# A change to a kernel

A Trainium2 kernel in raw Bass. Each change is traced through the code before it is run; then its result is given, and at the end why.

## The inputs

From the reference program:

~~~python
D_MODEL = 1024
BATCH = 1
SEQ = 256
DEPTH = 1
CONV_CH = 512
CONV_WIDTH = 31
N_HEADS = 8
HEAD_DIM = 64
ATTN_W = N_HEADS * HEAD_DIM
MOBA_BLOCK = 256
MOBA_TOPK = 3
Q_CHUNK = 128
N_EXPERTS = 32
TOP_K = 4
D_FF = D_MODEL
SWIGLU_LIMIT = 7.0
SWIGLU_ALPHA = 1.702
MOE_ROWS = 256
N_IN = 2 * CONV_CH + 3 * ATTN_W + 2 * D_MODEL
EPS = 1e-6
kernel_name = "hybrid_conformer_moba_moe_block"
_drawn_inputs = setup_inputs
def setup_inputs(seed: int = 0) -> dict:
    key = jax.random.key(seed)
    ks = jax.random.split(key, 20)
    L, D, C, A, E, F = DEPTH, D_MODEL, CONV_CH, ATTN_W, N_EXPERTS, D_FF
    n = jax.random.normal
    f32 = jnp.float32
    return {
        "x": n(ks[0], (BATCH, SEQ, D), f32),
        "norm1_g": 1.0 + 0.01 * n(ks[1], (L, D), f32),
        "w_in": n(ks[2], (L, D, N_IN), f32) * D ** -0.5,
        "b_gates": 0.01 * n(ks[3], (L, 2 * D), f32),
        "conv_dw": n(ks[4], (L, CONV_WIDTH, C), f32) * CONV_WIDTH ** -0.5,
        "conv_dw_b": 0.01 * n(ks[5], (L, C), f32),
        "conv_ln_g": 1.0 + 0.01 * n(ks[6], (L, C), f32),
        "conv_ln_b": 0.01 * n(ks[7], (L, C), f32),
        "w_conv_out": n(ks[8], (L, C, D), f32) * C ** -0.5,
        "q_norm_g": 1.0 + 0.01 * n(ks[9], (L, HEAD_DIM), f32),
        "k_norm_g": 1.0 + 0.01 * n(ks[10], (L, HEAD_DIM), f32),
        "w_attn_out": n(ks[11], (L, A, D), f32) * A ** -0.5,
        "w_out": n(ks[12], (L, D, D), f32) * D ** -0.5,
        "norm2_g": 1.0 + 0.01 * n(ks[13], (L, D), f32),
        "w_router": n(ks[14], (L, D, E), f32) * D ** -0.5,
        "b_router": 0.01 * n(ks[15], (L, E), f32),
        "w_up_gate": n(ks[16], (L, E, D, 2 * F), f32) * D ** -0.5,
        "b_up_gate": 0.01 * n(ks[17], (L, E, 2 * F), f32),
        "w_down": n(ks[18], (L, E, F, D), f32) * F ** -0.5,
        "b_down": 0.01 * n(ks[19], (L, E, D), f32),
    }
def setup_inputs(seed=0):
    import zlib
    import numpy as np
    out = dict(_drawn_inputs(seed))
    spreads = {}
    factors = {'norm1_g': 2.987,
     'b_gates': 8.0,
     'conv_dw_b': 8.72,
     'conv_ln_g': 68.217,
     'conv_ln_b': 76.35,
     'q_norm_g': 22.674,
     'k_norm_g': 8.0,
     'b_router': 10.332,
     'b_up_gate': 25.768,
     'b_down': 95.153,
     'norm2_g': 12.052}
    for name, (base, spread) in spreads.items():
        noise = np.random.default_rng([zlib.crc32(name.encode()), seed]).standard_normal(out[name].shape)
        drawn = base * np.exp(spread * noise) if base else spread * noise
        out[name] = __import__('jax').numpy.asarray(drawn.astype(out[name].dtype))
    for name, factor in factors.items():
        out[name] = (out[name] * factor).astype(out[name].dtype)
    return out
~~~

## The kernel

This version passes the check below. Parts that the changes do not touch are left out, as marked.

~~~python
import concourse.bass as bass
from concourse import mybir
from contextlib import ExitStack
F32 = mybir.dt.float32
F32R = mybir.dt.float32r
I32 = mybir.dt.int32
U32 = mybir.dt.uint32
ALU = mybir.AluOpType
ACT = mybir.ActivationFunctionType
AX = mybir.AxisListType
P = 128
T = 256
MT = T // P
D = 1024
KD = D // P
CC = 512
KC = CC // P
TAPS = 31
WARM = 13
HEADS = 8
HD = 64
E = 32
TOPK = 4
FF = 1024
# ... lines 25 to 31 left out
ITEMS = TOPK * T // SLOTS + E
# ... lines 33 to 37 left out
UPS = 2
DOWNS = 1
# ... lines 40 to 44 left out
def hybrid_block(nc, x, norm1_g, w_in, b_gates, conv_dw, conv_dw_b, conv_ln_g, conv_ln_b, w_conv_out,
                 q_norm_g, k_norm_g, w_attn_out, w_out, norm2_g, w_router, b_router,
                 w_up_gate, b_up_gate, w_down, b_down, out):
    ctx = ExitStack()
    with ctx:
# ... lines 50 to 56 left out
        UP_EVEN, EVEN_AT = sb_placed("up_even", KD * 2 * FF)
        UP_ODD, ODD_AT = sb_placed("up_odd", KD * 2 * FF)
        DOWN_EVEN, DOWN_AT = sb_placed("down_even", KD * D)
        DOWN_ODD, ODD_DOWN_AT = sb_placed("down_odd", KD * D)
        up = [r[:, :].rearrange("p (k n) -> p k n", k=KD) for r in (UP_EVEN, UP_ODD)]
        down = [r[:, :].rearrange("p (k n) -> p k n", k=KD) for r in (DOWN_EVEN, DOWN_ODD)]
        REG_U, REG_E = DOWN_ODD[:, 0:2048], DOWN_ODD[:, 4096:8192]
        E_AT = ODD_DOWN_AT + 4 * 4096
        REG_H = sb("reg_h", [P, 2048])
        REG_M = sb("reg_m", [P, 1280])
        REG_R = sb("reg_r", [P, 1152])
        slots = [REG_E, DOWN_EVEN[:, 0:4096], DOWN_EVEN[:, 4096:8192]]
# ... lines 69 to 80 left out
        ao_r = [part(n, ODD_AT, 4096 + 1024 * i, 1024)[:, :].rearrange("p (k t) -> p k t", k=KC)
                for i, n in enumerate(("ao_hi", "ao_lo"))]
        def tmp(at, n, **kw):
            v = UP_ODD[:, at:at + n]
            return v.rearrange("p (a b) -> p a b", **kw) if kw else v
        gates = tmp(0, 4096, a=16)
        xg = tmp(0, 2048, a=KD)
        squares = tmp(0, 1024)
        x_squares = tmp(2048, 1024)
        qn = tmp(2048, 1024, a=MT)
        kn = tmp(3072, 1024, a=MT)
        aT = tmp(4096, 1024, a=KC)
        cv = tmp(6144, 1024, a=KC)
        xc = tmp(7168, 1024, a=KC)
# ... lines 95 to 102 stand in the diff
        prod = REG_R[:, 0:512].rearrange("p (a b) -> p a b", a=2)
        hx = REG_H[:, :].rearrange("p (m d) -> p m d", m=MT)
        uT = REG_U.rearrange("p (k t) -> p k t", k=KD)
        mixT = uT
        def features(m):
            return hx[:, m, :].rearrange("t (f k) -> t k f", k=KD)
# ... lines 109 to 120 stand in the diff
        actT = REG_R[:, 896:1152].rearrange("p (r s) -> p r s", r=KD)
        XT = REG_R[:, 0:KD * SLOTS].rearrange("p (k s) -> p k s", k=KD)
        hot = REG_R[:, 512:512 + MT * SLOTS].rearrange("p (m s) -> p m s", m=MT)
        hotg = REG_R[:, 640:896].rearrange("p (m s) -> p m s", m=MT)
        outs = UP_EVEN[:, 0:2048].rearrange("p (m d) -> p m d", m=MT)
        bdown = REG_M[0:2 * E, 768:1280]
        gT = sb("gates_t", [2 * E, T])
        wr = REG_M[:, 0:KD * E].rearrange("p (k e) -> p k e", k=KD)
        ident = sb("ident", [P, P])
        tri = REG_M[:, 768:768 + P]
        ones = REG_M[:, 896:896 + P]
# ... lines 132 to 135 left out
        dwT = REG_M[:, 256:256 + KC * TAPS].rearrange("p (c w) -> p c w", c=KC)
        epst = sb("epst", [P, 1])
        st = sb("st", [P, 24])
        ssqk = sb("ssqk", [P, 2 * MT * HEADS])
        rqk = sb("rqk", [P, 2 * MT * HEADS])
        steep = sb("steep", [P, MT * HEADS])
# ... lines 142 to 145 left out
        brt = REG_M[:, 516:516 + E]
        lg = REG_M[:, 256:256 + MT * (E + 4)].rearrange("p (m e) -> p m e", m=MT)
        kept = REG_M[:, 665:665 + MT * (E + 4)].rearrange("p (m e) -> p m e", m=MT)
        ev = REG_M[:, 380:380 + MT * E].rearrange("p (m e) -> p m e", m=MT)
        top = REG_M[:, 633:633 + 16 * MT].rearrange("p (m a j) -> p m a j", m=MT, a=2)
        gt4 = REG_M[:, 444:444 + MT * TOPK].rearrange("p (m j) -> p m j", m=MT)
        gate = sb("gate", [P, MT, E])
        msk = REG_M[:, 452:452 + MT * E].rearrange("p (m e) -> p m e", m=MT)
        pos = sb("pos", [P, MT, E])
        steps_over = REG_M[0:E, 548:548 + MAX_TILES]
        wide = REG_M[0:E, 556:556 + 1]
        key = REG_M[0:E, 557:557 + 4]
        turn = REG_M[0:E, 561:561 + 1]
        before = REG_M[0:E, 562:562 + E]
        at_turn = REG_M[0:E, 594:594 + E + 1]
        exp_col = REG_M[0:E, 630:630 + 3]
        by_turn = REG_M[0:E, 627:627 + 2]
        later = REG_M[0:E, 629:629 + 1]
        cum = sb("cum", [1, TABLE], I32)
        pick = sb("pick", [P, E])
# ... lines 166 to 171 left out
        u2T = nc.alloc_sbuf_tensor_at("u2t", [P, KD * P], F32, offset=nc.sbuf_base - 4 * KD * P)[:, :].rearrange("p (k t) -> p k t", k=KD)
        hotT = sb("hotT", [P, MT, P], F32R)
        bgc = par[:, 0:16]
        dwb, lng, lnb = par[:, 16:20], par[:, 20:24], par[:, 24:28]
        qg, kg = par[:, 28:29], par[:, 29:30]
        bank = [ctx.enter_context(nc.psum_tensor(f"bank{i}", [P, 512], F32)) for i in range(8)]
        UP, ROWS, GA, YB = bank[0:4]
        GT = ROWS[2 * E:4 * E, T:2 * T]
        def up_columns(a, k, q):
# ... lines 181 to 190 stand in the diff
        par_in, g1_in, small_in, bup_in, bdown_in, out_sem = sems("par_in g1_in small_in bup_in bdown_in out_sem")
        x_in = [sem(f"x_in{m}") for m in range(MT)]
        half_in = [[sem(f"half_in{s}_{b}") for b in range(2)] for s in range(2)]
        first_half_used = sem("first_half_used")
        g0_in = [sem(f"g0_in{c}") for c in range(4)]
        up_in = [[sem(f"up_in{a}_{c}") for c in range(UPS)] for a in range(2)]
        up_row = {j: sem(f"up_row{j}") for j in (0, 1, 2, 4, 5, 6)}
        first_row = [sem(f"first_row{k}") for k in range(7)]
        last_up = [sem(f"last_up{c}") for c in range(UPK)]
        last_in = [sem(f"last_in{c}") for c in range(5)]
        down_in = [[sem(f"down_in{a}_{c}") for c in range(DOWNS)] for a in range(2)]
        pool_const, expert_const = sems("pool_const expert_const")
        act_step, dve_step, pool_step = sems("act_step dve_step pool_step")
        bank_full = [sem(f"bank_full{i}") for i in range(4)]
        bank_free = [sem(f"bank_free{i}") for i in range(4)]
        ssx, rstd_ready, rstd_row, u_ready, par_full, par_ready = sems("ssx rstd_ready rstd_row u_ready par_full par_ready")
        w_hi_ready, w_lo_ready, u_hi_ready, u_lo_ready = sems("w_hi_ready w_lo_ready u_hi_ready u_lo_ready")
        mix_hi, mix_lo, cv_hi, cv_lo, o_hi = sems("mix_hi mix_lo cv_hi cv_lo o_hi")
        q_copied, qk_std, rqk_ready, qk_scaled, qkT_full, qkT_ready = sems("q_copied qk_std rqk_ready qk_scaled qkT_full qkT_ready")
        s_full, nmx_ready, exp_done, rsm_ready = sems("s_full nmx_ready exp_done rsm_ready")
# ... lines 211 to 219 stand in the diff
        xt_ready, scattered_left, scattered, hotT_full, hotT_ready = sems("xt_ready scattered_left scattered hotT_full hotT_ready")
        up_done = [sem(f"up_done{c}") for c in range(UPS)]
        down_left = sem("down_left")
        down_done = [sem(f"down_done{c}") for c in range(DOWNS)]
        clip_ready, lin_ready, sigm_ready, act_ready, actT_ready = sems("clip_ready lin_ready sigm_ready act_ready actT_ready")
        y_high, y_ready, moe_step = sems("y_high y_ready moe_step")
        out_first, out_second = sems("out_first out_second")
        block = ctx.enter_context(nc.Block())
# ... lines 228 to 291 left out
        def out_used(eng, quarter):
            if quarter < 3:
                eng.wait_ge(out_quarter, quarter + 1)
            else:
                full(eng, U_OUT + 3)
        @block.sync
        def _(sp):
            for m in range(MT):
                sp.dma_start(hx[:, m, :], x[m * P:(m + 1) * P, :]).then_inc(x_in[m], 16)
            def up_part(a, c, n):
# ... lines 302 to 311 stand in the diff
                             w_up_gate[e, :, :].rearrange("(p k) n -> p (k n)", k=KD)[:, n * first:n * end]
                             ).then_inc(up_in[a][first // UPK], 16)
            def load_down(a, first, end, e):
# ... lines 315 to 320 stand in the diff
                sp.dma_start(UP_EVEN[:, n * k + first:n * k + end],
                             w_up_gate[0, :, :].rearrange("(p k) n -> p (k n)", k=KD)[:, n * k + first:n * k + end]
                             ).then_inc(first_row[k], 16)
            def load_half(i, b):
                if i >= 3:
                    half_used(sp, i - 2, b)
                sp.dma_start(w_half(i, b)[2], half_source(i, b)).then_inc(half_in[(i - 1) % 2][b], 16)
            def load_parameters():
# ... lines 329 to 337 left out
                sp.dma_start(wr[:], w_router.rearrange("(p k) n -> p k n", k=KD)).then_inc(small_in, 16)
            first = w_whole(0)[2]
            for c in range(4):
                sp.dma_start(first[:, 2 * c:2 * c + 2, 0:256], win[:, 2 * c:2 * c + 2, 0:256]).then_inc(g0_in[c], 16)
            sp.dma_start(first[:, :, 256:512], win[:, :, 256:512]).then_inc(g0_rest, 16)
# ... lines 343 to 347 left out
            load_down(1, 1, 4, 1)
            sp.dma_start(up_part(0, 3, 4 * FF), w_up_gate[0, :, :].rearrange("(p k) n -> p (k n)", k=KD)[:, 12 * FF:16 * FF]
                         ).then_inc(first_row[6], 16)
            for i in range(3, CONV_W):
                for b in range(2):
                    load_half(i, b)
                if i in (3, 4):
                    load_up_rows(1, 3 + i, 4 + i, 1)
                if i == 5:
# ... lines 357 to 369 stand in the diff
            sp.wait_ge(cv_lo, 2)
            load_up_rows(1, 3, 4, 1)
            load_half(OUT_W + 1, 0)
            load_first_row(0)
            load_half(OUT_W + 1, 1)
            sp.wait_ge(mix_ready, 4)
            load_up_rows(1, 0, 1, 1)
            sp.wait_ge(mix_lo, 4)
            load_down(1, 0, 1, 1)
            out_used(sp, 0)
            load_down(0, 0, 1, 0)
            out_used(sp, 1)
            load_up_rows(1, 1, 2, 1)
            load_down(0, 1, 2, 0)
            out_used(sp, 2)
# ... lines 385 to 394 stand in the diff
                return sp.value_load(cum[0:1, bass.ds(t + T_FIRST, 1)], min_val=1, max_val=ITEMS - 1)
            def fetch_up(a, e, items):
                n = UPK * 2 * FF
                for c in range(UPS):
                    sp.wait_ge(up_done[c], items)
                    sp.dma_start(up_part(a, c, n), w_up_gate[bass.ds(e, 1), :, :].rearrange("e (p k) n -> p (e k n)", k=KD)[:, n * c:n * c + n]
                                 ).then_inc(up_in[a][c], 16)
            def fetch_third_up(a, items):
                n = 2 * FF
                for j, k in enumerate(FIRST_ROWS):
# ... lines 405 to 407 left out
                    first, end = (6, 8) if k == 7 else (k, k + 1)
                    sp.dma_start((UP_EVEN, UP_ODD)[a][:, n * first:n * end],
                                 w_up_gate[2, :, :].rearrange("(p k) n -> p (k n)", k=KD)[:, n * first:n * end]
                                 ).then_inc(up_in[a][k // UPK], 16)
            def fetch_down(a, e, items):
                n = DOWNK * D
                for c in range(DOWNS):
                    sp.wait_ge(down_done[c], items)
                    sp.dma_start(down_part(a, c, n), w_down[bass.ds(e, 1), :, :].rearrange("e (p r) n -> p (e r n)", r=KD)[:, n * c:n * c + n]
                                 ).then_inc(down_in[a][c], 16)
            def fetch_last_up(a, e, items):
                n = 2 * FF
                src = w_up_gate[bass.ds(e, 1), :, :].rearrange("e (p k) n -> p (e k n)", k=KD)
                sp.wait_ge(up_done[0], items)
                sp.dma_start(up_part(a, 0, UPK * n), src[:, 0:UPK * n]).then_inc(up_in[a][0], 16)
                sp.wait_ge(up_done[1], items)
                for c in range(UPK):
                    sp.dma_start(up_part(a, UPK + c, n), src[:, n * (UPK + c):n * (UPK + c + 1)]).then_inc(last_up[c], 16)
            def fetch_last_down(a, e, items):
                n = 2 * D
                sp.wait_ge(down_done[DOWNS - 1], items)
                src = w_down[bass.ds(e, 1), :, :].rearrange("e (p r) n -> p (e r n)", r=KD)
                for c in range(3):
                    sp.dma_start(down_part(a, c, n), src[:, n * c:n * c + n]).then_inc(last_in[c], 16)
                for half in range(2):
                    pair = [t.rearrange("p (r n) -> p r n", r=2)[:, :, 512 * half:512 * half + 512]
                            for t in (down_part(a, 3, n), src[:, 3 * n:4 * n])]
                    sp.dma_start(pair[0], pair[1]).then_inc(last_in[3 + half], 16)
# ... lines 436 to 444 left out
            load_down(0, 0, 4, 2)
            sp.wait_ge(cum_ready, 1)
            fetch(3, 1, fetch_down)
            with sp.Fori(2, E // 2 - 1) as pair:
                for a in range(2):
                    fetch(sp.snap(2 * pair + a), a, fetch_down)
# ... lines 451 to 457 left out
        def _(pool):
# ... lines 459 to 461 left out
            nc.gpsimd.affine_select(out=ident[:], in_=ones[:], compare_op=ALU.is_equal, fill=0.0,
                                    base=0, pattern=[[-1, P]], channel_multiplier=1).then_inc(pool_const, 1)
            nc.gpsimd.affine_select(out=tri[:], in_=ones[:], compare_op=ALU.is_gt, fill=0.0,
                                    base=0, pattern=[[1, P]], channel_multiplier=-1).then_inc(pool_const, 1)
            nc.gpsimd.iota(iota[:], [[1, T + 1]], base=0, channel_multiplier=0,
                           allow_small_or_imprecise_dtypes=True).then_inc(pool_const, 1)
# ... lines 468 to 472 left out
            nc.gpsimd.affine_select(out=dist[:, 0:P], in_=dist[:, 0:P], compare_op=ALU.is_ge, fill=FAR,
                                    base=0, pattern=[[-1, P]], channel_multiplier=1).then_inc(pool_const, 1)
            nc.gpsimd.affine_select(out=dist[:, P:3 * P], in_=dist[:, P:3 * P], compare_op=ALU.is_ge, fill=FAR,
                                    base=P, pattern=[[-1, T]], channel_multiplier=1).then_inc(pool_const, 1)
            nc.gpsimd.memset(hp, 0.0).then_inc(pool_const, 1)
            for h in range(HEADS):
                nc.gpsimd.memset(steep[:].rearrange("p (m h) -> p m h", m=MT)[:, :, h:h + 1], -2.0 ** (8.0 * (h + 1) / HEADS)).then_inc(slopes_set, 1)
# ... lines 480 to 488 left out
            for q in range(4):
                pool.wait_ge(pool_const, 6 + 2 * q)
                nc.gpsimd.tensor_copy(pick[q * E:(q + 1) * E, :], ident[0:E, 0:E]).then_inc(pool_const, 1)
                pool.wait_ge(pool_const, 7 + 2 * q)
                nc.gpsimd.memset(quarter_of[q * E:(q + 1) * E, q * SLOTS:(q + 1) * SLOTS], 1.0).then_inc(pool_const, 1)
            pool.wait_ge(pool_const, 14)
            pool.wait_ge(par_in, 16 * 8)
            pool.wait_ge(small_in, 32)
            nc.gpsimd.tensor_tensor(wr, wr, g2c[:].unsqueeze(2).to_broadcast([P, KD, E]), ALU.mult).then_inc(wr_ready, 1)
        @block.scalar
        def _(act):
# ... lines 500 to 505 left out
            act.wait_ge(pool_const, 1)
# ... lines 507 to 510 left out
            nc.scalar.activation(st[:, 2:4], st[:, 0:2], ACT.Sqrt, bias=epst[:], scale=1.0 / D).then_inc(ssx, 1)
            def weights_high(i, b):
# ... lines 513 to 519 left out
                nc.scalar.activation(hi, w, ACT.Identity).then_inc(w_hi_ready, 1)
            weights_high(0, 1)
            for half in range(2):
                act.wait_ge(u_ready, half + 1)
                ks = slice(4 * half, 4 * half + 4)
                nc.scalar.activation(u_r[0][half], uT[:, ks, :], ACT.Identity).then_inc(u_hi_ready, 1)
# ... lines 526 to 528 left out
            nc.scalar.activation(aT[:, 2:4, :], bank[(U_G + 1) % 4][:].rearrange("p (a b) -> p a b", a=2),
                                 ACT.Identity).then_inc(bank_free[(U_G + 1) % 4], 1)
# ... lines 531 to 539 left out
            for i, t in enumerate((qn, kn)):
                for m in range(MT):
                    u = U_G + 4 + 2 * i + m
                    full(act, u)
                    nc.scalar.activation(t[:, m, :], bank[u % 4][:], ACT.Identity).then_inc(q_copied, 1)
                    for h in range(HEADS):
# ... lines 546 to 553 left out
            for m in range(MT):
                u = U_G + 8 + m
                full(act, u)
                nc.scalar.activation(vv[:, m, :], bank[u % 4][:], ACT.Identity).then_inc(bank_free[u % 4], 1)
# ... lines 558 to 565 left out
            for i in range(16):
                if i == 1:
                    act.wait_ge(par_ready, 4)
                    for j in range(4):
                        t, m = divmod(j, 2)
                        act.wait_ge(qkT_full, j + 1)
                        nc.scalar.activation((qT, kT)[t][:, :, m * P:(m + 1) * P], bank[4 + j][:].rearrange("p (a b) -> p a b", a=4),
                                             ACT.Identity, scale=(qg, kg)[t]).then_inc(qkT_ready, 1)
                h = i - EXPS
                if 0 <= h < HEADS:
# ... lines 576 to 582 left out
                if 0 <= h < HEADS:
                    act.wait_ge(rsm_ready, h + 1)
                    s = sc[h % 3]
                    nc.scalar.activation(s[:, 0:P], s[:, 0:P], ACT.Identity, scale=rsm[:, h % 2, 0:1]).then_inc(p_scaled, 1)
                    nc.scalar.activation(s[:, P:3 * P], s[:, P:3 * P], ACT.Identity, scale=rsm[:, h % 2, 1:2]).then_inc(p_scaled, 1)
                h = i - EXPS - 2
                if 0 <= h < HEADS:
# ... lines 590 to 592 left out
                    nc.scalar.activation(pT[h % 2], T_BANK[:, 0:384].rearrange("p (a b) -> p a b", a=3),
                                         ACT.Identity).then_inc(t_read, 1)
                c, odd = divmod(i - EXPS - 4, 2)
                if 0 <= c < KC and not odd:
                    act.wait_ge(pv_done, 2 * c + 2)
                    nc.scalar.activation(ao_r[0][:, c, :], O_BANK[:, 0:T], ACT.Identity).then_inc(o_hi, 1)
                if i % 4 >= 2 and i < 12:
                    gate_bank(2 * (i // 4) + i % 2, ACT.Identity)
# ... lines 601 to 608 left out
            nc.scalar.activation(gates[:, 0:12, :], gates[:, 0:12, :], ACT.Sigmoid).then_inc(gates_ready, 1)
# ... lines 610 to 614 left out
            for c in range(KC):
# ... lines 616 to 618 left out
            for b in range(2):
                act.wait_ge(cT_ready, 2 * b + 2)
                nc.scalar.activation(cv_r[0][:, 2 * b:2 * b + 2, :], cv[:, 2 * b:2 * b + 2, :], ACT.Identity).then_inc(cv_hi, 1)
# ... lines 622 to 625 left out
            for b in range(4):
                act.wait_ge(mix_ready, b + 1)
# ... lines 628 to 630 left out
                nc.scalar.activation(m_r[0][b], mixT[:, 2 * b:2 * b + 2, :], ACT.Identity).then_inc(mix_hi, 1)
# ... lines 632 to 635 left out
            for m in range(MT):
                freed(act, U_OUT + m)
                step(nc.scalar.activation(squares2, columns(hx[:, m, :], 0), ACT.Square, accum_out=st[:, 22 + m:23 + m]))
            step(nc.scalar.activation(st[:, 20:22], st[:, 22:24], ACT.Identity, bias=epst[:], scale=1.0 / D))
            for m in range(MT):
                freed(act, U_OUT + 2 + m)
                step(nc.scalar.activation(squares2, columns(hx[:, m, :], 1), ACT.Square, accum_out=st[:, 12 + m:13 + m]))
                nc.scalar.activation(st[:, 14 + m:15 + m], st[:, 12 + m:13 + m], ACT.Sqrt, bias=st[:, 20 + m:21 + m], scale=1.0 / D).then_inc(std2, 1)
                if m == 0:
                    u = U_U2T + 2
# ... lines 646 to 651 stand in the diff
                nc.scalar.activation(gt4[:, m, :], top[:, m, 0, 0:TOPK], ACT.Exp, bias=st[:, 16 + m:17 + m],
                                     accum_out=st[:, 18 + m:19 + m]).then_inc(expg, 1)
            for m in range(MT):
                nc.scalar.activation(ev[:, m, :], lg[:, m, 0:E], ACT.Exp, bias=st[:, 16 + m:17 + m]).then_inc(expg, 1)
            act.wait_ge(gt_full, 1)
            nc.scalar.activation(gT[:], GT, ACT.Identity).then_inc(gt_copied, 1)
            act.wait_ge(cum_ready, 1)
            for half in range(2):
                act.dma_start(bdown[half * E:(half + 1) * E, :], b_down[:, 512 * half:512 * half + 512]).then_inc(bdown_in, 16)
            items = act.value_load(cum[0:1, E:E + 1], min_val=1, max_val=ITEMS - 1)
            with act.Fori(0, items) as n:
# ... lines 663 to 666 left out
                for half, done in enumerate((down_left, down_done[DOWNS - 1])):
                    act.wait_ge(done, n + 1)
                    r = slice(half * 64, half * 64 + 64)
                    nc.scalar.activation(ys[0:64, half, :], YB[r, :], ACT.Identity, scale=gslot[r, :]).then_inc(y_high, 1)
            for half, done in enumerate((scattered_left, scattered)):
                act.wait_ge(done, items + 1)
                nc.scalar.activation(outs[:, 0, 512 * half:512 * half + 512], acc[half][:], ACT.Identity).then_inc(out_first, 1)
# ... lines 674 to 676 left out
        def _(dve):
# ... lines 678 to 724 left out
            nc.vector.tensor_copy(dwT[:], PAR_BANK[:, 64:64 + KC * TAPS].rearrange("p (c w) -> p c w", c=KC)).then_inc(par_ready, 1)
            dve.wait_ge(par_ready, 4)
            landed = [0] * KC
            def taps(first, end, channels=range(KC)):
                for w in range(first, end):
                    for c in channels:
# ... lines 731 to 733 left out
                        else:
                            dve.wait_ge(dve_step, landed[c])
                            ins = nc.vector.scalar_tensor_tensor(cv[:, c, :], tap, dwT[:, c, w:w + 1], cv[:, c, :], ALU.mult, ALU.add)
                            if w == TAPS - 1 and c == KC - 1:
# ... lines 738 to 740 left out
            dve.wait_ge(pool_const, 6)
# ... lines 742 to 763 left out
            dve.wait_ge(slopes_set, HEADS)
            nc.vector.tensor_tensor(rqk[:, 0:MT * HEADS], rqk[:, 0:MT * HEADS], steep[:], ALU.mult).then_inc(rqk_ready, 1)
# ... lines 766 to 780 left out
            for h in range(HEADS + 1):
                if h < HEADS:
                    s = sc[h % 3]
                    slope = 2.0 ** (-8.0 * (h + 1) / HEADS)
                    dve.wait_ge(s_full, h + 1)
# ... lines 786 to 802 left out
            taps(after[HEADS + 1], TAPS - 2)
# ... lines 804 to 810 left out
            dve.wait_ge(pv_done, HEADS)
# ... lines 812 to 815 left out
            step(nc.vector.scalar_tensor_tensor(xc, MEAN_BANK[:, 0:T].unsqueeze(1).to_broadcast([P, KC, T]), -1.0 / CC, cv,
# ... lines 817 to 844 left out
            def mix_add(b):
                u = U_CONV + b
                full(dve, u)
                if b >= 1:
                    dve.wait_ge(mix_ready, b)
# ... lines 850 to 853 left out
                nc.vector.tensor_tensor(mixT[:, 2 * b:2 * b + 2, :], mixT[:, 2 * b:2 * b + 2, :], prod, ALU.add).then_inc(mix_ready, 1)
# ... lines 855 to 869 left out
            def add_to_h(n, m):
                u = U_OUT + 2 * n + m
                full(dve, u)
                hs = columns(hx[:, m, :], n)
                nc.vector.tensor_tensor(hs, hs, bank[u % 4][:].rearrange("p (f c) -> p f c", c=4), ALU.add).then_inc(bank_free[u % 4], 1)
# ... lines 875 to 883 left out
            def build_sel(e):
                nc.vector.tensor_scalar(sel[:], quarter_of[:], pick[:, e], None, ALU.mult).then_inc(sel_ready, 1)
            done(nc.vector.memset(lg[:, :, E:E + 4], -LARGEST))
            done(nc.vector.memset(top[:, :, 1, 0:4], -LARGEST))
            dve.wait_ge(pool_const, 14)
            build_sel(slice(0, 1))
            def turned_half(m, b):
                u = U_U2T + 2 * b + m
                full(dve, u)
                nc.vector.tensor_copy(u2T_half(m, b), bank[u % 4][:].rearrange("p (a b) -> p a b", a=4)).then_inc(bank_free[u % 4], 1)
            def rstd_of(m):
                dve.wait_ge(std2, m + 1)
                nc.vector.reciprocal(st[:, 6 + m:7 + m], st[:, 14 + m:15 + m]).then_inc(rstd2, 1)
# ... lines 897 to 908 stand in the diff
                step(nc.vector.scalar_tensor_tensor(lg[:, m, 0:E], LOGITS[m], st[:, 6 + m:7 + m], brt[:], ALU.mult, ALU.add))
            def largest(m):
                step(nc.vector.max(top[:, m, 0, :], lg[:, m, 0:E]))
                step(nc.vector.match_replace(kept[:, m, :], top[:, m, :, 0:4], lg[:, m, :], LARGEST))
            def choose(m):
                nc.vector.tensor_tensor(msk[:, m, :], kept[:, m, 0:E], lg[:, m, 0:E], ALU.not_equal).then_inc(tab_ready, 1)
            def place_tokens(m):
# ... lines 916 to 932 left out
            dve.wait_ge(counts_full, 1)
# ... lines 934 to 936 left out
            nc.vector.tensor_scalar(steps_over[:, 1:MAX_TILES], slot_starts, COUNTS, None, ALU.is_lt).then_inc(counts_read, 1)
            dve.wait_ge(counts_read, 1)
# ... lines 939 to 1012 left out
            for half, done in enumerate((scattered_left, scattered)):
                dve.wait_ge(done, items + 1)
                nc.vector.tensor_copy(outs[:, 1, 512 * half:512 * half + 512], acc[2 + half][:]).then_inc(out_second, 1)
        @block.tensor
        def _(pe):
# ... lines 1018 to 1026 left out
            for j in range(WARM):
                mm(acc[j % 4][:, 0:T], hotT[:, 0, :], hotT[:].rearrange("p m t -> p (m t)"), start=True, stop=True)
            pe.wait_ge(pool_const, 1)
# ... lines 1030 to 1095 left out
            for c in range(KC):
# ... lines 1097 to 1099 left out
            def half_products(o, lhs, rhs, b, clear, ks=range(KD // 2)):
                for k in ks:
                    for i, (x, y) in enumerate(((0, 0), (0, 1), (1, 0))):
                        ins = mm(o, lhs(x, k), rhs(y, k), start=(clear and k == 0 and i == 0),
                                 stop=(b == 1 and k == KD // 2 - 1 and i == 2), skip_group_check=True)
# ... lines 1105 to 1119 left out
            def channel_group(i, after):
                for b in range(2):
                    split(i, b)
                    w = w_half(i, b)
                    for c in range(KC):
# ... lines 1125 to 1131 left out
                        elif b == 0 and c == KC - 1:
# ... lines 1133 to 1135 left out
            def out_product(j, n, m, ks=range(2)):
                w = w_half(OUT_W + j // 2, j % 2)
                u = U_OUT + 2 * n + m
                if j == 0:
                    claim(u)
                for k in ks:
                    for i, (x, y) in enumerate(((0, 0), (0, 1), (1, 0))):
                        ins = mm(bank[u % 4][:], m_r[x][j][:, k, m * P:(m + 1) * P], columns(w[y][:, k, :], n),
                                 start=(j == 0 and k == 0 and i == 0), stop=(j == 3 and k == 1 and i == 2), skip_group_check=True)
                if j == 3 and ks[-1] == 1:
                    ins.then_inc(bank_full[u % 4], 1)
                return ins
# ... lines 1148 to 1152 left out
            def scores(c):
                pair = [head(h) for h in (2 * c, 2 * c + 1)]
# ... lines 1155 to 1158 left out
                for i, (r, _) in enumerate(pair):
                    mm(S_BANKS[i][:, 0:P], qT[r, c, 0:P], kT[r, c, 0:P], start=True, stop=True)
                for i, (r, _) in enumerate(pair):
                    mm(S_BANKS[i][:, P:3 * P], qT[r, c, P:T], kT[r, c, :], start=True, stop=True).then_inc(s_full, 1)
# ... lines 1163 to 1169 left out
            def attend(c):
                pair = [head(h)[0] for h in (2 * c, 2 * c + 1)]
# ... lines 1172 to 1175 left out
                for i, r in enumerate(pair):
                    mm(O_BANK[r, 0:P], v[i][0], pT[i][:, 0, :], start=True, stop=True)
                for i, r in enumerate(pair):
                    mm(O_BANK[r, P:T], v[i][0], pT[i][:, 1, :], start=True, stop=False)
                for i, r in enumerate(pair):
                    mm(O_BANK[r, P:T], v[i][1], pT[i][:, 2, :], start=False, stop=True).then_inc(pv_done, 1)
            def qk_transposes():
                pe.wait_ge(qk_scaled, 2)
                for j in range(4):
                    i, m = divmod(j, 2)
                    for c in range(KC):
                        ins = nc.tensor.transpose(bank[4 + j][:, c * P:(c + 1) * P], (qn, kn)[i][:, m, c * P:(c + 1) * P], ident[:])
                    ins.then_inc(qkT_full, 1)
            def between(i):
# ... lines 1190 to 1192 left out
                if 0 <= c < KC and not odd:
                    scores(c)
                if 0 <= i - SCORES - 3 < HEADS:
                    transposed_probs(i - SCORES - 3)
                c, odd = divmod(i - SCORES - 5, 2)
                if 0 <= c < KC and not odd:
# ... lines 1199 to 1204 left out
            def branch(i, base, src, b, before=None, after=None):
# ... lines 1206 to 1210 left out
                for c in range(2):
                    ch = 2 * (b % 2) + c
                    ins = product3(bank[u % 4][:, c * T:(c + 1) * T], lambda a, k: w[a][:, k, ch * P:(ch + 1) * P],
                                   lambda a, k: src[a][:, k, :], KC, before=before if c == 0 else None)
# ... lines 1215 to 1218 left out
            def conv_mean():
                pe.wait_ge(nmx_ready, 2 * HEADS)
# ... lines 1221 to 1233 left out
            pe.wait_ge(o_read, KC)
# ... lines 1235 to 1240 left out
            for j in range(3):
                split(OUT_W + j // 2, j % 2)
                pe.wait_ge(mix_lo, j + 1)
                for n in range(2):
                    for m in range(MT):
                        ins = out_product(j, n, m)
                ins.then_inc(out_quarter, 1)
            def transpose_h(m, b):
                u = U_U2T + 2 * b + m
                claim(u)
# ... lines 1251 to 1278 stand in the diff
                        before(m)
                    for q in range(REP):
                        ins = mm(o[q * SLOTS:(q + 1) * SLOTS, 0:256], hot[:, m, :], hx[:, m, 256 * q:256 * q + 256],
                                 start=(m == 0), stop=(m == MT - 1))
                ins.then_inc(gathered, 1)
            def bias(n):
                pe.wait_ge(sel_ready, n + 1)
                mm(UP[:], sel[:], bup[:], start=True, stop=False, skip_group_check=True)
# ... lines 1287 to 1293 stand in the diff
            claim(U_TAB + 1)
            mm(bank[(U_TAB + 1) % 4][:, 0:E], ones[:], msk[:, 0, :], start=True, stop=False)
            pe.wait_ge(tab_ready, MT)
            mm(bank[(U_TAB + 1) % 4][:, 0:E], tri[:], msk[:, 1, :], start=False, stop=True).then_inc(bank_full[(U_TAB + 1) % 4], 1)
            claim(U_WIDE)
            mm(COUNTS, msk[:, 0, :], ones[:, 0:1], start=True, stop=False)
            mm(COUNTS, msk[:, 1, :], ones[:, 0:1], start=False, stop=True).then_inc(counts_full, 1)
            freed(pe, U_TAB)
            gather(GA, lambda m: pe.wait_ge(hot_built, m + 1))
            clear(1)
            pe.wait_ge(wide_ready, 1)
            pe.wait_ge(counts_read, 1)
            mm(bank[U_WIDE % 4][0:E, 0:1], tri[0:E, 0:E], wide[:], start=True, stop=True).then_inc(bank_full[U_WIDE % 4], 1)
            clear(2)
            clear(3)
# ... lines 1309 to 1338 left out
                gates_turned(0)
                gates_turned(1).then_inc(gt_full, 1)
            table_steps = {0: rank_experts, 1: order_experts, 2: add_tiles, 3: list_tiles, 4: turn_gates}
            def scatter(n):
                for half, done in enumerate((scattered_left, scattered)):
                    pe.wait_ge(y_ready, 2 * n + 1 + half)
                    for m in range(MT):
# ... lines 1346 to 1352 stand in the diff
                    pe.wait_ge(lin_ready, n)
                    bias(n)
                pe.wait_ge(xt_ready, n + 1)
                for j, k in enumerate(FIRST_ROWS if first else range(KD)):
# ... lines 1357 to 1363 stand in the diff
                        ins = mm(UP[q * SLOTS:(q + 1) * SLOTS, :], XT[:, k, :], up_columns(a, k, q),
                                 start=False, stop=(j == KD - 1), skip_group_check=True)
                    if j % UPK == UPK - 1:
                        ins.then_inc(up_done[j // UPK], 1)
                    elif first and j in up_row:
                        ins.then_inc(up_row[j], 1)
                    if first and j in table_steps:
# ... lines 1371 to 1379 left out
                if first:
                    pe.wait_ge(gt_copied, 1)
                gather(ROWS)
                def next_bias():
                    pe.wait_ge(clip_ready, n + 1)
                    pe.wait_ge(lin_ready, n + 1)
                    bias(n + 1)
                if not last:
# ... lines 1388 to 1394 stand in the diff
                        pe.wait_ge(last_in[r // 2 + (half if r == KD - 2 else 0)], 16)
                    row = (2 * half + r % 2) * SLOTS
                    ins = mm(YB[row:row + SLOTS, :], actT[:, r, :], down[a][:, r, half * 512:(half + 1) * 512],
                             start=(r < 2), stop=(r >= KD - 2), skip_group_check=True)
                    if (r, half) == (KD - 1, 0):
                        ins.then_inc(down_left, 1)
                ins.then_inc(down_done[DOWNS - 1], 1)
            def tiles_of(e, a, pair, last=False):
                first = pe.value_load(cum[0:1, bass.ds(e, 1)], min_val=0, max_val=ITEMS - 1)
                end = pe.value_load(cum[0:1, bass.ds(e + 1, 1)], min_val=1, max_val=ITEMS - 1)
                with pe.Fori(first, end) as n:
                    tile(n, a, pair, last=last)
            end = pe.alloc_register("first_end")
            with pe.Fori(0, end) as n:
                tile(n, 0, 0, first=True)
                pe.wait_ge(cum_ready, 1)
                pe.reg_load(end, cum[0:1, 1:2])
            tiles_of(1, 1, 0)
            for j in range(4):
                mm(acc[j][:], ident[:], hx[:, j // 2, j % 2 * 512:(j % 2 + 1) * 512], start=False, stop=False, skip_group_check=True)
            pe.wait_ge(bdown_in, 32)
            for m in range(MT):
                for half in range(2):
                    r = slice(half * E, half * E + E)
                    mm(acc[2 * m + half][:], gT[r, m * P:(m + 1) * P], bdown[r, :], start=False, stop=False, skip_group_check=True)
            with pe.Fori(1, E // 2 - 1) as pair:
                for a in range(2):
                    tiles_of(pe.snap(2 * pair + a), a, pair)
# ... lines 1423 to 1427 left out
_INS = ["x", "norm1_g", "w_in", "b_gates", "conv_dw", "conv_dw_b", "conv_ln_g", "conv_ln_b", "w_conv_out",
        "q_norm_g", "k_norm_g", "w_attn_out", "w_out", "norm2_g", "w_router", "b_router",
        "w_up_gate", "b_up_gate", "w_down", "b_down"]
def kernel(**inputs):
# ... lines 1432 to 1441 left out
    result = nc.dram_tensor("out_0", (T, D), F32, kind="ExternalOutput").ap()
    hybrid_block(nc, *args, result)
    r = run_bass_kernel_spmd(nc, [arrays], core_ids=[0])
    return r.results[0]["out_0"].reshape(1, T, D)
~~~

## The check

Each version is built for the chip and then run in the instruction-level simulator with its race detector on. The run must end, and the outputs must be finite and agree with the reference within bounds. A version can fail by a data race, a semaphore race, a deadlock, NaN or inf, wrong values, a read of memory that it has not written, or a refusal by the build. The simulator fills memory that was never written with NaN and refuses most reads of bytes that still belong to an earlier tile. The race detector takes semaphore waits and drains, with what follows from them, as order. Queue order serves between TensorE's matmuls and transposes, except in the row-tile case below; on another engine it does not order a compute instruction's write after an earlier compute instruction's read, whatever the distance. It also counts as data races, when nothing orders them, two engines on one PSUM bank and 32-partition quadrant, reads included; two matmuls from different row tiles of one tiling mode into one bank and quadrant; and two Pool instructions in which different Q7 cores both read or both write the same 16 partitions, the cores being counted from each operand's start partition. A wait on an engine's compute instruction covers its earlier compute instructions. Most reads of SBUF or PSUM bytes last written under another tensor's name are refused, padding included.

## Change 1, to the kernel above

~~~diff
--- before.py
+++ after.py
@@ -95,8 +95,8 @@
         pT = [tmp(7168 + 384 * i, 384, a=3) for i in range(2)]
         hp = tmp(8192, KC * (T + TAPS - 1), a=KC)
         dist = tmp(9344, 384)
-        qT = tmp(9728, 1024, a=KC)
-        kT = tmp(10752, 1024, a=KC)
+        qT = tmp(10240, 1024, a=KC)
+        kT = tmp(11264, 1024, a=KC)
         vv = REG_U[:, 1024:2048].rearrange("p (a b) -> p a b", a=MT)
         sq = REG_U[:, 0:1024].rearrange("p (a b) -> p a b", a=KC)
         rstd_c = csum = REG_M[:, 1024:1280]
@@ -109,12 +109,12 @@
         def columns(t, n):
             return t.rearrange("p (f c) -> p f c", c=KD)[:, :, 4 * n:4 * n + 4]
         def u2T_half(m, b):
-            return (u2T[:, 0:4, :], (u2T[:, 4:8, :], u2T_second)[m == 1 and b == 0])[m != b]
+            return u2T_second[b] if m else u2T[:, 4 * b:4 * b + 4, :]
         rows = REG_R[0:30, 512:640]
         dwr = REG_R[0:TAPS, 0:512]
         sc = [REG_R[:, 384 * i:384 * i + 384] for i in range(3)]
-        squares2 = REG_R[:, 576:1088].rearrange("p (f c) -> p f c", c=4)
-        u2T_second = REG_R[:, 0:512].rearrange("p (k t) -> p k t", k=4)
+        parts = REG_M[:, 1024:1280].rearrange("p (m t) -> p m t", m=MT)
+        u2T_second = [REG_R[:, i:i + 512].rearrange("p (k t) -> p k t", k=4) for i in (0, 576)]
         trow = REG_R[0:1, 1088:1088 + ITEMS]
         past = REG_R[0:E, 1024:1024 + ITEMS]
         ACT_A, ACT_B, ACT_C = [REG_M[:, 256 * i:256 * i + 256] for i in range(3)]
@@ -181,10 +181,12 @@
             return up[a][:, k, :].rearrange("p (g f) -> p g f", g=2)[:, :, 256 * q:256 * q + 256]
         S_BANKS, T_BANK, O_BANK = bank[4:6], bank[6], bank[7]
         PAR_BANK, RSTD_BANK = bank[4:6]
-        LOGITS = [b[:, 0:E] for b in bank[6:8]]
+        PARTS = [b[:, 0:P] for b in bank[6:8]]
+        LOGITS = [b[:, P:P + E] for b in bank[6:8]]
         COUNTS = ROWS[0:E, 2 * E:2 * E + 1]
         MEAN_BANK, VAR_BANK = bank[4:6]
         acc = bank[4:8]
+        squares2 = acc[1][:].rearrange("p (f c) -> p f c", c=4)
         def sems(names):
             return [sem(n) for n in names.split()]
         g0_rest = sem("g0_rest")
@@ -211,9 +213,9 @@
         p_scaled, t_full, t_read, pv_done, o_read = sems("p_scaled t_full t_read pv_done o_read")
         a_ready, cv_done, csum_ready, norm_ready, cT_ready = sems("a_ready cv_done csum_ready norm_ready cT_ready")
         slopes_set, mean_full, var_full, conv_std, conv_rstd, rstd_full = sems("slopes_set mean_full var_full conv_std conv_rstd rstd_full")
-        gates_ready, mix_ready, out_quarter = sems("gates_ready mix_ready out_quarter")
+        gates_ready, mix_ready, out_quarter, out_eighth = sems("gates_ready mix_ready out_quarter out_eighth")
         wr_ready, std2, rstd2, v0_ready, expg, tab_ready = sems("wr_ready std2 rstd2 v0_ready expg tab_ready")
-        logits_full, counts_full, counts_read = sems("logits_full counts_full counts_read")
+        parts_full, parts_copied, logits_full, counts_full, counts_read = sems("parts_full parts_copied logits_full counts_full counts_read")
         gate_ready, wide_ready, cum_ready = sems("gate_ready wide_ready cum_ready")
         gt_full, gt_copied, turn_copied, lead_ready, order_ready = sems("gt_full gt_copied turn_copied lead_ready order_ready")
         hot_built, rest_built, sel_ready, gathered, rows_turned = sems("hot_built rest_built sel_ready gathered rows_turned")
@@ -302,10 +304,6 @@
                 return (UP_EVEN, UP_ODD)[a][:, n * c:n * c + n]
             def down_part(a, c, n):
                 return (DOWN_EVEN, DOWN_ODD)[a][:, n * c:n * c + n]
-            def load_up(a, c, e):
-                n = 4 * FF
-                sp.dma_start(up_part(a, c, n), w_up_gate[e, :, :].rearrange("(p k) n -> p (k n)", k=KD)[:, n * c:n * c + n]
-                             ).then_inc(up_in[a][c // 2], 16)
             def load_up_rows(a, first, end, e):
                 n = 2 * FF
                 sp.dma_start((UP_EVEN, UP_ODD)[a][:, n * first:n * end],
@@ -315,6 +313,10 @@
                 n = 2 * D
                 sp.dma_start((DOWN_EVEN, DOWN_ODD)[a][:, n * first:n * end],
                              w_down[e, :, :].rearrange("(p r) n -> p (r n)", r=KD)[:, n * first:n * end]
+                             ).then_inc(down_in[a][0], 16)
+            def load_down_columns(a, first, end, e):
+                sp.dma_start((DOWN_EVEN, DOWN_ODD)[a][:, first:end],
+                             w_down[e, :, :].rearrange("(p r) n -> p (r n)", r=KD)[:, first:end]
                              ).then_inc(down_in[a][0], 16)
             def load_first_row(k, first=0, end=2 * FF):
                 n = 2 * FF
@@ -357,13 +359,15 @@
                     for q in range(4):
                         sp.dma_start(bup[q * E:(q + 1) * E, :].rearrange("e (g f) -> e g f", g=2),
                                      b_up_gate.rearrange("e (g h f) -> e g h f", g=2, h=4)[:, :, q, :]).then_inc(bup_in, 16)
+            sp.wait_ge(s_full, HEADS)
+            load_up_rows(1, 5, 6, 1)
             load_half(CONV_W, 0)
             load_first_row(4)
             load_half(CONV_W, 1)
             load_first_row(1)
             sp.wait_ge(pv_done, HEADS)
             sp.wait_ge(cv_done, 1)
-            load_up(1, 2, 1)
+            load_up_rows(1, 4, 5, 1)
             for b in range(2):
                 load_half(OUT_W, b)
             load_up_rows(1, 2, 3, 1)
@@ -385,10 +389,13 @@
             load_first_row(3)
             load_down(0, 2, 3, 0)
             load_first_row(5, 0, FF)
+            sp.wait_ge(out_eighth, 1)
+            load_first_row(2, 0, FF)
+            load_down_columns(0, 6 * D, 7 * D, 0)
             out_used(sp, 3)
+            load_first_row(2, FF, 2 * FF)
             load_first_row(5, FF, 2 * FF)
-            load_first_row(2)
-            load_down(0, 3, 4, 0)
+            load_down_columns(0, 7 * D, 8 * D, 0)
             def expert_of(t):
                 return sp.value_load(cum[0:1, bass.ds(t + T_ORDER, 1)], min_val=0, max_val=E - 1)
             def items_before(t):
@@ -646,6 +653,9 @@
                     full(act, u)
                     nc.scalar.activation(u2T_half(0, 1), bank[u % 4][:].rearrange("p (a b) -> p a b", a=4),
                                          ACT.Identity).then_inc(bank_free[u % 4], 1)
+            act.wait_ge(parts_full, 2)
+            act.wait_ge(parts_copied, 1)
+            nc.scalar.activation(parts[:, 1, :], PARTS[1], ACT.Identity).then_inc(parts_copied, 1)
             nc.scalar.activation(mx[:, 0, 0:1], epst[:], ACT.Exp)
             act.wait_ge(v0_ready, 1)
             for m in range(MT):
@@ -897,12 +907,14 @@
                 dve.wait_ge(rstd2, m + 1)
             add_to_h(0, 0)
             add_to_h(0, 1)
+            add_to_h(1, 0)
             turned_half(0, 0)
-            add_to_h(1, 0)
+            add_to_h(1, 1)
             turned_half(1, 0)
-            add_to_h(1, 1)
+            turned_half(1, 1)
             rstd_of(0)
-            turned_half(1, 1)
+            dve.wait_ge(parts_full, 1)
+            nc.vector.tensor_copy(parts[:, 0, :], PARTS[0]).then_inc(parts_copied, 1)
             dve.wait_ge(small_in, 32)
             def biased(m):
                 dve.wait_ge(logits_full, m + 1)
@@ -1251,28 +1263,40 @@
                 for j in range(4):
                     ins = nc.tensor.transpose(bank[u % 4][:, j * P:(j + 1) * P], features(m)[:, 4 * b + j, :], ident[:])
                 ins.then_inc(bank_full[u % 4], 1)
-            def logits(m, b):
+            def logit_parts(m, b):
                 freed(pe, U_U2T + 2 * b + m)
                 for j in range(4):
-                    ins = mm(LOGITS[m], u2T_half(m, b)[:, j, :], wr[:, 4 * b + j, :], start=(b == 0 and j == 0), stop=(b == 1 and j == 3))
+                    ins = mm(PARTS[m][j * E:(j + 1) * E, :], wr[:, 4 * b + j, :], u2T_half(m, b)[:, j, :],
+                             start=(b == 0), stop=(b == 1), skip_group_check=True)
                 return ins
+            def add_parts(m):
+                pe.wait_ge(parts_copied, m + 1)
+                mm(LOGITS[m], parts[:, m, :], pick[:], start=True, stop=True).then_inc(logits_full, 1)
             def clear(j):
                 mm(acc[j][:, 0:T], hotT[:, 0, :], hotT[:].rearrange("p m t -> p (m t)"), start=True, stop=False, skip_group_check=True)
             split(OUT_W + 1, 1)
             pe.wait_ge(mix_lo, 4)
-            out_product(3, 0, 0)
-            out_product(3, 0, 1)
+            for n in range(2):
+                for m in range(MT):
+                    ins = out_product(3, n, m, (0,))
+            ins.then_inc(out_eighth, 1)
+            out_product(3, 0, 0, (1,))
+            out_product(3, 0, 1, (1,))
+            out_product(3, 1, 0, (1,))
             transpose_h(0, 0)
-            out_product(3, 1, 0)
+            out_product(3, 1, 1, (1,))
             transpose_h(1, 0)
-            out_product(3, 1, 1)
             transpose_h(0, 1)
+            transpose_h(1, 1)
             pe.wait_ge(wr_ready, 1)
-            logits(0, 0)
-            transpose_h(1, 1)
-            logits(0, 1).then_inc(logits_full, 1)
-            logits(1, 0)
-            logits(1, 1).then_inc(logits_full, 1)
+            logit_parts(0, 0)
+            logit_parts(0, 1).then_inc(parts_full, 1)
+            logit_parts(1, 0)
+            pe.wait_ge(pool_const, 14)
+            add_parts(0)
+            logit_parts(1, 1).then_inc(parts_full, 1)
+            clear(0)
+            add_parts(1)
             def gather(o, before=None):
                 for m in range(MT):
                     if before:
@@ -1287,7 +1311,6 @@
             freed(pe, U_U2T + 2)
             pe.wait_ge(bup_in, 64)
             bias(0)
-            clear(0)
             pe.wait_ge(tab_ready, 1)
             claim(U_TAB)
             mm(bank[U_TAB % 4][:, 0:E], tri[:], msk[:, 0, :], start=True, stop=True).then_inc(bank_full[U_TAB % 4], 1)
@@ -1346,7 +1369,7 @@
                         ins = mm(acc[2 * m + half][:], hotT[:, m, :], ys[:, half, :], start=False, stop=False, skip_group_check=True)
                     ins.then_inc(done, 1)
             def up_landed(a, c, pair):
-                return 16 * pair + ((48, 32), (64, 48))[a][c]
+                return 16 * pair + ((48, 32), (64, 64))[a][c]
             def tile(n, a, pair, first=False, last=False):
                 if last:
                     pe.wait_ge(clip_ready, n)
@@ -1357,7 +1380,7 @@
                     if last and k >= UPK:
                         pe.wait_ge(last_up[k - UPK], 16)
                     elif first and k < 7:
-                        pe.wait_ge(first_row[k], 32 if k == 5 else 16)
+                        pe.wait_ge(first_row[k], 32 if k in (2, 5) else 16)
                     elif not first and k % UPK == 0:
                         pe.wait_ge(up_in[a][k // UPK], up_landed(a, k // UPK, pair))
                     for q in range(REP):
@@ -1388,7 +1411,7 @@
                     next_bias()
                 pe.wait_ge(actT_ready, n + 1)
                 if not last:
-                    pe.wait_ge(down_in[a][0], 16 * pair + (32 if a == 1 else 64))
+                    pe.wait_ge(down_in[a][0], 16 * pair + (32 if a == 1 else 80))
                 order = [(r, half) for r in range(KD - 2) for half in range(2)] + [(r, half) for half in range(2) for r in (KD - 2, KD - 1)]
                 for r, half in order:
                     if last and r % 2 == 0 and (half == 0 or r == KD - 2):
~~~

### Trace

1. Inventory, in diff order.
 - qT moves to UP_ODD 10240:11264, kT to 11264:12288.
 - u2T_half gives m=0 the two halves of u2T, and m=1 REG_R 0:512 and 576:1088.
 - New `parts` in REG_M 1024:1280.
 - PARTS is columns 0:128 and LOGITS columns 128:160 of banks 6 and 7. squares2 moves to bank 5.
 - New semaphores out_eighth, parts_full, parts_copied.
 - load_up is removed and load_down_columns added.
 - SP: row 5 of UP_ODD loads after s_full 8 and row 4 later. Row 2 of UP_EVEN and the last quarter of DOWN_EVEN split around out_eighth.
 - ACT copies PARTS[1]. DVE reorders its adds and turns, and copies PARTS[0].
 - PE splits out_product 3 by k, builds logits in column tiles, sums them with pick, and moves clear(0).
 - Counts: up_landed a=1 (64,64), first_row[2] 32, down_in[0] 80.

2. Is the early row 5 load safe? Row k of UP_ODD starts at 2048k, so row 5 is 10240:12288, exactly qT and kT. hp ends at 8192+4*286=9336 and dist at 9728, both in row 4, which still waits for pv_done and cv_done. s_full rises once per head, on `mm(S_BANKS[i][:, P:3 * P], qT..., kT...).then_inc(s_full, 1)`, so 8 covers every PE read of qT and kT. The ACT writes of both precede those matmuls. Columns 11776:12288 are newly occupied; every tmp() view ends at or below 12288 and no other covers them. The placed parts in the omitted lines cannot be checked.

3. Could `sp.wait_ge(s_full, HEADS)` stop SP before weights that the scores need? Everything before CONV_W has been issued by then. Scores for c=3 come at i=SCORES+6, ahead of the last attend, whose pv_done SP already awaited before OUT_W. CONV_W feeds the conv branch, after attention. The interleaving loop itself is left out; the printed order shows no cycle.

4. Counts. up_in[1][1]: rows 6, 7, 5, 4 give 64. up_in[1][0]: rows 3, 2, 0, 1 give 64. Pair 1 adds one fetch of 16, so 80, matching 16*pair+64. down_in[0]: three load_down and two column loads make 80; load_down(0,0,4,2) makes 96 at pair 1. first_row[2] receives two DMAs, 32. first_row[5] remains 32. All waits ask for the full total, so partial DMA increments cannot satisfy them.

5. Does out_eighth free what it overwrites? PE runs out_product(3,n,m,(0,)) for all four (n,m) and increments on the last; matmuls complete in order. DOWN_EVEN 6144:7168 is the first k row of 1024 in the last half slot (4096+2048), and `w[y][:, k, :]` with k=0 is what has been consumed. UP_EVEN 4096:5120 would be the same row of the split copy. The definition of w_half is left out; the k-major reading fits the old 2048-column loads per quarter. Row 5's second half, like both k=1 rows, still waits for out_used(3).

6. out_product with ks=(0,): `ks[-1] == 1` is false, so bank_full is untouched; with (1,) it increments once. start needs j==0, stop needs k==1. All four banks still accumulate, since no other start falls in them: transpose_h(0,0) goes to unit U_U2T, which claims the bank of U_OUT+0 after its add.

7. Deadlock over the new orders? PE: (3,0,0), (3,0,1), (3,1,0), T(0,0), (3,1,1), T(1,0), T(0,1), T(1,1). DVE: add(0,0), add(0,1), add(1,0), turn(0,0), add(1,1), turn(1,0), turn(1,1). T(0,0) needs add(0,0); add(1,1) needs (3,1,1), behind T(0,0), fine. T(1,0) needs add(0,1), T(0,1) needs add(1,0), T(1,1) needs add(1,1). ACT frees U_U2T+2 after its first std2. No cycle.

8. Now add(1,0) can run beside T(0,0). T reads features 0 to 3 of each group of 8 in hx[:,0]; the add writes features 4 to 7. Bytes are disjoint. The same interleaving already ran unordered: the ACT square of columns(hx,0) follows only freed(U_OUT), beside the add on columns(hx,1). add(1,1) with T(1,0) is alike.

9. Logit arithmetic. Output PARTS[m][32j:32j+32, 0:128], lhsT wr [128,32], rhs [128,128], K=128: one row tile, legal column starts. start at b=0 clears only quadrant j, so the four j groups do not erase each other. b=1 accumulates; between (1,0) and (1,1) only add_parts(0) in bank 6 intervenes, not bank 7. Then parts.T @ pick sums over j, since pick stacks four identities: the result is [token, expert], the right shape and sum. `pe.wait_ge(pool_const, 14)` covers pick: six constants plus eight. Multiplying by 1.0 adds no material rounding.

10. Bank conflicts on 6 and 7. DVE reads PARTS[0] after parts_full 1; PE returns to bank 6 after parts_copied 1. ACT reads PARTS[1] after parts_full 2; PE writes bank 7 after parts_copied 2. Can ACT's increment meet the wait for 1? `act.wait_ge(parts_copied, 1)` orders it second. DVE reads LOGITS only after logits_full. clear(2) and clear(3) stay behind counts_read. add_parts' start clears bits of finished groups only.

11. Does the handshake stall? DVE's copy needs std2 1 and parts_full 1. ACT reaches parts_full 2 after both std2 increments. PE needs parts_copied 1 before logit_parts(1,1), and DVE depends on none of ACT's new copy. It closes.

12. squares2 in bank 5: fp32 ACT output to PSUM, legal, 512 columns. Earlier accesses to VAR_BANK precede the out products through DVE's frees. Next there is clear(1), behind tab_ready; DVE's second rstd waits std2 2. clear(1) clears the whole bank's bits, so leftover squares in 256:512 are overwritten, not added to.

13. clear(0) moves ahead of the routing. Bank 4 has no live reader after MEAN_BANK and hotT is the zero operand as before.

14. u2T_second[1] at 576:1088 overlaps hotg, actT and past, but not hot, which is 512:576 with SLOTS=32. logits_full 1 now fires before logit_parts(1,1) reads it. Does DVE write there between? largest and biased write lg, top and kept, in REG_M. Table work waits on units PE issues after add_parts(1). The place_tokens body is hidden, but it consumes such a unit.

15. parts in REG_M 1024:1280: csum's last use precedes the mix. bdown overlaps it, but its DMA follows cum_ready, after logits_full. Full 128x256 is written under REG_M before being read.

16. No fault found. The riskiest accesses are the k=0 overwrites at out_eighth, closed by `ins.then_inc(out_eighth, 1)` on the last k=0 product, given a k-major layout, and the hx overlap, closed by disjoint columns. The forecast is a pass, with hidden layouts as the remaining doubt.

Verdict before the run: it passes the check (chance of passing: 82 in 100).

### Result

The version passed the check. It also gave the right result on a Trainium2 chip.

## Why change 1 passed

A near version failed with a data race:

~~~text
RaceCondition: Single-core race (core 0)
WRITE(u2t_68) without proper synchronization with prior op READ(u2t_68) which is PE instruction #1114, but this WRITE is only synchronized with PE instructions through #1113.
Prior Instruction I-2840 :  PE Matmult wait:S[bank_free2]>=9 out=[dt.float32@bank6_set:[[512, 32], [1, 128]]] in=[dt.float32@u2t_68_set:[[1024, 128], [1, 128]], dt.float32@reg_m_set:[[1280, 128], [1, 32]]] start_tensor_calc=True stop_tensor_calc=False tile_size=(128, 32) tile_position=(0, 0) 
[cut]
~~~

From that version to this one:

~~~diff
--- before.py
+++ after.py
@@ -110,11 +110,10 @@
             return t.rearrange("p (f c) -> p f c", c=KD)[:, :, 4 * n:4 * n + 4]
         def u2T_half(m, b):
-            return (u2T[:, 0:4, :], (u2T[:, 4:8, :], u2T_second)[m == 1 and b == 0])[m != b]
+            return u2T_second[b] if m else u2T[:, 4 * b:4 * b + 4, :]
         rows = REG_R[0:30, 512:640]
         dwr = REG_R[0:TAPS, 0:512]
         sc = [REG_R[:, 384 * i:384 * i + 384] for i in range(3)]
         parts = REG_M[:, 1024:1280].rearrange("p (m t) -> p m t", m=MT)
-        squares2 = REG_R[:, 576:1088].rearrange("p (f c) -> p f c", c=4)
-        u2T_second = REG_R[:, 0:512].rearrange("p (k t) -> p k t", k=4)
+        u2T_second = [REG_R[:, i:i + 512].rearrange("p (k t) -> p k t", k=4) for i in (0, 576)]
         trow = REG_R[0:1, 1088:1088 + ITEMS]
         past = REG_R[0:E, 1024:1024 + ITEMS]
@@ -188,4 +187,5 @@
         MEAN_BANK, VAR_BANK = bank[4:6]
         acc = bank[4:8]
+        squares2 = acc[1][:].rearrange("p (f c) -> p f c", c=4)
         def sems(names):
             return [sem(n) for n in names.split()]
~~~

The easiest place to break was the reuse of `u2T`. Change 1 issues `transpose_h(1, 1)` before `logit_parts(0, 0)`. The DVE's `turned_half(1, 1)` waits only for the bank filled by that transpose, so it may run while the logit matmuls still read the m=0 halves. The line that keeps this right is `return u2T_second[b] if m else u2T[:, 4 * b:4 * b + 4, :]`: m=1 never writes `u2T`.

In the near version the old selector sends (m, b) = (1, 1) to `u2T[:, 0:4, :]`, the buffer of (0, 0). The message names PE instruction #1114, a matmul at tile position (0, 0) into bank6 reading `u2t` with `reg_m`. That is the j=0 matmul of `logit_parts(0, 0)`. The write is synchronized only through #1113, likely the last matmul of `transpose_h(1, 1)`. The message does not name the writer; `turned_half(1, 1)` is likely.

In the kernel before the change `logits(0, 0)` stood ahead of `transpose_h(1, 1)`, so the wait for the transpose covered that read. The rule comes from the message: a write needs a wait that covers another engine's earlier read.

`squares2` had to leave REG_R 576:1088, because `u2T_second[1]` now fills exactly those columns. Keeping it there was not run.

The trace in hindsight. The trace reached the pass without testing the deciding pair. Step 14 asks about `u2T_second[1]` against table buffers, but no step asks whether `turned_half(1, 1)` can overwrite what `logit_parts(0, 0)` reads; step 16 names other accesses as the riskiest.

Step 11 is false in "DVE depends on none of ACT's new copy": `biased(1)` waits for logits_full 2, which `add_parts(1)` gives only after parts_copied 2, ACT's increment. No cycle follows, since ACT's copy waits only for parts_full 2 and for DVE's copy of PARTS[0], and neither needs `biased(1)`.

The counts of step 4 recount correctly: 64 and 64, 80 then 96, 32.

Steps 3, 5, 12, 13 and 14 rest in part on left-out lines: the interleaving, the `w_half` layout, bank 4 and 5 history, and SLOTS. The pass settles these doubts for the simulator.

To carry over. When a producer's trigger (here a transpose) is moved ahead of a reader on the same engine, check every buffer that the triggered write reuses: the old wait may have been the only thing that covered the read.
